# A change to a kernel

A Trainium2 kernel in raw Bass. Each change is traced through the code before it is run; then its result is given, and at the end why.

## The inputs

From the reference program:

~~~python
D_MODEL = 1024
BATCH = 1
SEQ = 2048
DEPTH = 1
D_MIX = D_MODEL
D_POOL = D_MIX // 2
D_SGU = D_MIX - D_POOL
POOL_WINDOWS = (2, 4, 8, 16)
N_POOL_GROUPS = len(POOL_WINDOWS)
POOL_GROUP = D_POOL // N_POOL_GROUPS
N_SGU_HEADS = 4
SGU_HEAD = D_SGU // N_SGU_HEADS
CHUNK = 128
SPLITS = (D_POOL, 2 * D_POOL, 2 * D_POOL + D_SGU, 2 * D_POOL + 2 * D_SGU)
D_IN_PROJ = 2 * D_POOL + 3 * D_SGU
DEEPNORM_ALPHA = (2.0 * DEPTH) ** 0.25
DEEPNORM_BETA = (8.0 * DEPTH) ** -0.25
LN_EPS = 1e-5
kernel_name = "hybrid_pool_sgu_deepnorm_adaln"
_drawn_inputs = setup_inputs
def setup_inputs(seed: int = 0) -> dict:
    key = jax.random.key(seed)
    ks = jax.random.split(key, 16)
    f32 = jnp.float32
    x = jax.random.normal(ks[0], (BATCH, SEQ, D_MODEL), f32)
    c = jax.random.normal(ks[1], (BATCH, D_MODEL), f32)
    w_ada = jax.random.normal(ks[2], (DEPTH, D_MODEL, 3 * D_MODEL), f32) * (0.5 * D_MODEL ** -0.5)
    b_ada = jax.random.normal(ks[3], (DEPTH, 3 * D_MODEL), f32) * 0.02
    w_in = jax.random.normal(ks[4], (DEPTH, D_MODEL, D_IN_PROJ), f32) * D_MODEL ** -0.5
    w_pool = jax.random.normal(ks[5], (DEPTH, N_POOL_GROUPS, POOL_GROUP, POOL_GROUP), f32) * POOL_GROUP ** -0.5
    pool_scale = 1.0 + 0.1 * jax.random.normal(ks[6], (DEPTH, D_POOL), f32)
    sgu_ln_g = 1.0 + 0.1 * jax.random.normal(ks[7], (DEPTH, N_SGU_HEADS, SGU_HEAD), f32)
    sgu_ln_b = 0.02 * jax.random.normal(ks[8], (DEPTH, N_SGU_HEADS, SGU_HEAD), f32)
    w_sgu = jax.random.normal(ks[9], (DEPTH, N_SGU_HEADS, CHUNK, CHUNK), f32) * CHUNK ** -0.5
    b_sgu = 1.0 + 0.1 * jax.random.normal(ks[10], (DEPTH, N_SGU_HEADS, CHUNK), f32)
    w_out = jax.random.normal(ks[11], (DEPTH, D_MIX, D_MODEL), f32) * (D_MIX ** -0.5 * DEEPNORM_BETA)
    ln_g = 1.0 + 0.1 * jax.random.normal(ks[12], (DEPTH, D_MODEL), f32)
    ln_b = 0.02 * jax.random.normal(ks[13], (DEPTH, D_MODEL), f32)
    return {"x": x, "c": c, "w_ada": w_ada, "b_ada": b_ada, "w_in": w_in,
            "w_pool": w_pool, "pool_scale": pool_scale, "sgu_ln_g": sgu_ln_g,
            "sgu_ln_b": sgu_ln_b, "w_sgu": w_sgu, "b_sgu": b_sgu, "w_out": w_out,
            "ln_g": ln_g, "ln_b": ln_b}
def setup_inputs(seed=0):
    import zlib
    import numpy as np
    out = dict(_drawn_inputs(seed))
    spreads = {}
    factors = {'b_ada': 8.0,
     'pool_scale': 8.0,
     'sgu_ln_g': 8.0,
     'sgu_ln_b': 64.0,
     'b_sgu': 8.0,
     'ln_b': 2.772}
    for name, (base, spread) in spreads.items():
        noise = np.random.default_rng([zlib.crc32(name.encode()), seed]).standard_normal(out[name].shape)
        drawn = base * np.exp(spread * noise) if base else spread * noise
        out[name] = __import__('jax').numpy.asarray(drawn.astype(out[name].dtype))
    for name, factor in factors.items():
        out[name] = (out[name] * factor).astype(out[name].dtype)
    return out
~~~

## The kernel

This version passes the check below. Parts that the changes do not touch are left out, as marked.

~~~python
from contextlib import ExitStack
import concourse.bass as bass
from concourse import mybir
ALU = mybir.AluOpType
ACT = mybir.ActivationFunctionType
F32 = mybir.dt.float32
F32R = mybir.dt.float32r
P = 128
T = 512
TILES = T // P
G = 4
WINDOWS = (2, 4, 8, 16)
# ... lines 13 to 21 left out
MOD_COLS = 16
POOL_AFTER = (7, 10, 14, 18)
SGU_AFTER = (8, 10, 14, 17)
MIX_IN = (9, 11, 15, 19)
YS_IN = (10, 12, 16, 20)
FIRST_POOL_AFTER = (8, 11, 14, 18)
FIRST_SGU_AFTER = (10, 11, 14, 17)
FIRST_MIX_IN = (11, 12, 15, 19)
FIRST_YS_IN = (11, 12, 16, 20)
EARLY = (0, 4, 5, 6, 1, 2, 3, 7)
EARLY_CHANNEL = (4, 5, 6)
EARLY_LANDING = {0: 2, 4: 0, 5: 1, 6: 3, 1: 2, 2: 0, 3: 1, 7: 3}
FIRST_LOOP = 8
LAST_SPLITS_IN = {18: (20,), 19: (21, 22), 20: (23, 24, 25, 26, 27)}
LAST_ORDER = ((0, 0, (0, 1, 2)), (1, 0, (0, 1, 2)), (0, 0, (3,)), (1, 0, (3,)), (0, 1, (0, 1, 2, 3)),
              (1, 1, (0, 1, 2, 3)), (2, 0, (0, 1, 2, 3)), (2, 1, (0, 1, 2, 3)), (3, 0, (0, 1, 2, 3)))
LAST_DONE = ((0, 0), (1, 0), (0, 1), (1, 1), (2, 0), (2, 1), (3, 0), (3, 1), (3, 2))
# ... lines 39 to 52 stand in the diff
        self.sem, self.per_chunk, self.n = sem, per_chunk, per_chunk
    def begin(self, chunk):
        assert self.n == self.per_chunk
        self.chunk, self.n = chunk, 0
    def then(self, eng, instruction):
        self.n += 1
        instruction.then_inc(self.sem, 1)
        eng.wait_ge(self.sem, self.chunk * self.per_chunk + self.n)
def hybrid_layer(nc, x, x_channels, w_units, mod_units, vectors, b_gate, ln_g, ln_b, b_sgu, w_pool, w_sgu, out):
    D = x.shape[1]
    KT = D // P
    HALF = D // 2
    CHUNKS = x.shape[0] // T
    ALPHA = 2.0 ** 0.25
    assert D == 1024 and KT == 8 and CHUNKS >= 3 and UNITS % S_SLOTS == 0
    x_tiles = x.rearrange("(c j p) d -> c j p d", j=TILES, p=P)
    out_tiles = out.rearrange("(c j p) d -> c j p d", j=TILES, p=P)
    token_rows = nc.dram_tensor("token_rows", [2, T], F32).ap()
    with ExitStack() as ctx:
        def sb(name, shape, dt=F32):
            return ctx.enter_context(nc.sbuf_tensor(name, shape, dt))
        def sem(name):
            return ctx.enter_context(nc.semaphore(name))
        hH, hL = sb("h_high", [P, KT, T], F32R), sb("h_low", [P, KT, T], F32R)
        yH, yL = sb("y_high", [P, KT, T], F32R), sb("y_low", [P, KT, T], F32R)
        wF = sb("w_float", [P, F_SLOTS, 1024])
        wH, wL = sb("w_high", [P, S_SLOTS, 1024], F32R), sb("w_low", [P, S_SLOTS, 1024], F32R)
# ... lines 80 to 82 left out
        gv = sb("v_gelu", [P, TILES, T])
        wS, mS = sb("w_spare", [P, 1024]), sb("mod_spare", [P, 2, 1024])
        meanB, rstdB = sb("x_mean_rows", [P, T])[:, :], sb("x_rstd_rows", [P, T])[:, :]
# ... lines 86 to 89 left out
        X = sb("xa", [P, HALO + T])
        S = [sb("sum_a", [P, HALO + T]), sb("sum_b", [P, HALO + T])]
        hF = [s[:, HALO:] for s in S]
        halo = sb("xa_halo", [P, G, HALO])
        pH, pL = sb("pooled_high", [P, T], F32R), sb("pooled_low", [P, T], F32R)
        tanh = sb("tanh", [P, T])
        sga, sgb = sb("gate_a", [P, T]), sb("gate_b", [P, T])
        ug = sb("u_gelu", [P, T])
        mixed = sb("mixed", [P, T])
        yP = sb("y_pool", [P, T])
# ... lines 100 to 102 left out
        csilu = sb("c_silu", [P, KT])
# ... lines 104 to 115 left out
        macc = gv
# ... lines 117 to 119 left out
        xT = xn.rearrange("p j d -> p (j d)").rearrange("p (k t) -> p k t", t=T)
        wpF, bsguB, wsN = sgb, mixed, yP
        bgate_row = wS[0:1, :]
        A = ctx.enter_context(nc.psum_tensor("bank_a", [P, 4, T], F32))
        B = ctx.enter_context(nc.psum_tensor("bank_b", [P, 4, T], F32))
# ... lines 125 to 131 left out
        wsgu_landed, bgate_landed = sem("wsgu_landed"), sem("b_gate_landed")
        const_ready, ident_zero, mask_ready = sem("const_ready"), sem("ident_zero"), sem("mask_ready")
        x_rstd, v_rstd, z_rstd = sem("x_rstd_ready"), sem("v_rstd_ready"), sem("z_rstd_ready")
        w_high, w_low = sem("w_high_ready"), sem("w_low_ready")
# ... lines 136 to 138 left out
        mod_multiplied, mod_used = sem("mod_unit_used_by_tensor"), sem("mod_unit_used_by_vector")
        gate_added = sem("gate_unit_added")
        mod_summed, mod_ready = sem("mod_summed"), sem("mod_ready")
# ... lines 142 to 150 left out
        x_stats, x_ready, x_turned = sem("x_stats_ready"), sem("x_norm_ready"), sem("x_turned")
        h_high, h_low, h_full = sem("h_high_ready"), sem("h_low_ready"), sem("h_float_ready")
        x_last = sem("x_norm_ready_by_vector")
        v_gelu, v_stats, v_norm = sem("v_gelu_ready"), sem("v_stats_ready"), sem("v_norm_ready")
# ... lines 155 to 169 left out
        def wait(eng, s, value):
            if not isinstance(value, int) or value > 0:
                eng.wait_ge(s, value)
# ... lines 173 to 177 left out
        def places(first):
            if first:
# ... lines 180 to 189 left out
        def mod_column(k):
            return k + 1 if k < SINGLE else 3 + k // 2
        def w_of(c, n):
            if isinstance(c, int) and c == 0 and n in EARLY:
# ... lines 194 to 197 left out
        def m_slot(m):
            n = m_sem(m)
            return z[:, n, :] if n < TILES else (lngB[:, :], lnbB[:, :], mS[:, 0, :], mS[:, 1, :])[n - TILES]
# ... lines 201 to 205 left out
        def _(sp):
            def load_w(c, n):
                wait(sp, w_low, c * UNITS + n - F_SLOTS + 1)
                sp.dma_start(wF[:, n % F_SLOTS, :], w_units[n % UNITS]).then_inc(w_landed[n % F_SLOTS], 16)
            def load_m(m):
                before = m - M_SLOTS
                if before in PE_MODS:
                    sp.wait_ge(mod_multiplied, PE_MODS.index(before) + 1)
                elif before >= 0:
                    sp.wait_ge(mod_used, DVE_MODS.index(before) + 1)
                sp.dma_start(m_slot(m), mod_units[m]).then_inc(m_landed[m_sem(m)], 16)
            sp.dma_start(vec_rows[:, :], vectors).then_inc(vec_landed, 16)
            def load_early(unit):
                i = EARLY_LANDING[unit]
                held = [u for u in EARLY[:EARLY.index(unit)] if EARLY_LANDING[u] == i]
                if held:
# ... lines 222 to 229 stand in the diff
            load_m(3)
            load_early(4)
            load_m(4)
            load_m(5)
            load_early(5)
            load_early(6)
            load_m(6)
            load_m(7)
            load_early(1)
            for m in range(8, 12):
                load_m(m)
            load_early(2)
            sp.dma_start(wsN[:, :].rearrange("p (h s) -> p h s", h=G),
                         w_sgu.rearrange("h t s -> t h s")).then_inc(wsgu_landed, 16)
            sp.dma_start(wpF[:, :].rearrange("p (g d) -> p g d", g=G),
                         w_pool.rearrange("g c d -> c g d")).then_inc(small_landed, 16)
            sp.dma_start(bsguB[:, :], b_sgu.broadcast_to([P, G * P])).then_inc(small_landed, 16)
            for m in range(12, MOD_COLS):
# ... lines 248 to 255 stand in the diff
                        load_w(c, n + 2 * AHEAD)
                    if last and 6 <= n < 6 + 4:
                        sp.wait_ge(h_high, CHUNKS * KT)
                        sp.dma_start(xn[:, n - 6, :], w_units[IN_UNITS + 4 + n - 6]).then_inc(last_landed[n - 6], 16)
                    if first and n == 14:
# ... lines 261 to 272 stand in the diff
                        sp.dma_start(out_tiles[c - 1, j], z[:, j, :]).then_inc(z_stored[j], 16)
                    if not last and 6 <= n < 6 + TILES:
                        j = n - 6
                        sp.wait_ge(h_high, (c + 1) * KT)
                        sp.dma_start(xn[:, j, :], x_tiles[c + 1, j]).then_inc(xn_landed[j], 16)
                    if not last and n == 16:
                        sp.wait_ge(x_rstd, (c + 2) * TILES)
                        sp.dma_start(token_rows[0].rearrange("(j p) -> p j", p=P), xmv[:, :, 0],
                                     allow_slow_non_contiguous=True)\
                            .then_inc(rows_stored, 16)
                        sp.dma_start(token_rows[1].rearrange("(j p) -> p j", p=P), xrs[:, :],
                                     allow_slow_non_contiguous=True)\
                            .then_inc(rows_stored, 16)
                        for i in range(TILES):
                            sp.dma_start(xT[:, 2 * i:2 * i + 2, :], x_channels[c + 1][:, 2 * i:2 * i + 2, :])\
                                .then_inc(xT_landed[i], 16)
                    if not last and n == 17:
                        sp.wait_ge(rows_stored, (c + 1) * 32)
                        for r, rows in enumerate((meanB, rstdB)):
                            sp.dma_start(rows, token_rows[r:r + 1, :].broadcast_to([P, T]))\
                                .then_inc(token_rows_landed, 16)
                    if 17 <= n < 17 + TILES:
                        j = n - 17
                        if first:
                            sp.wait_ge(gate_added, GATE_UNITS + 1)
                            sp.wait_ge(gate_summed, 2)
                        else:
                            sp.wait_ge(z_stored[j], c * 16)
                        sp.dma_start(z[:, j, :], x_tiles[c, j]).then_inc(z_landed[j], 16)
            run_chunks(sp, chunk)
            for j in range(TILES - 1):
                sp.wait_ge(z_ready, (CHUNKS - 1) * TILES + j + 1)
                sp.dma_start(out_tiles[CHUNKS - 1, j], z[:, j, :]).then_inc(z_stored[j], 16)
            for half in range(2):
                cut = slice(half * HALF, (half + 1) * HALF)
                sp.wait_ge(tail_halves, half + 1)
                sp.dma_start(out_tiles[CHUNKS - 1, TILES - 1][:, cut], z[:, TILES - 1, cut])\
                    .then_inc(z_stored[TILES - 1], 16)
            for j in range(TILES):
                sp.wait_ge(z_stored[j], (CHUNKS + (j == TILES - 1)) * 16)
        @block.gpsimd
        def _(pool):
# ... lines 315 to 342 left out
            def chunk(c, first, last):
                if not first:
# ... lines 345 to 356 left out
        def _(act):
            def early_high(unit):
                i = EARLY_LANDING[unit]
                nth = sum(1 for u in EARLY[:EARLY.index(unit) + 1] if EARLY_LANDING[u] == i)
                act.wait_ge(early_landed[i], nth * 16)
                nc.scalar.activation(early_w(unit)[0], early_float(unit), ACT.Copy).then_inc(w_high, 1)
            def split_high(c, n):
                wait(act, unit_done, c * UNITS + n - S_SLOTS + 1)
                before = sum(1 for u in EARLY if EARLY_LANDING[u] == n % F_SLOTS) - len(EARLY) // F_SLOTS
                act.wait_ge(w_landed[n % F_SLOTS], (c * (UNITS // F_SLOTS) + n // F_SLOTS + 1 + before) * 16)
                nc.scalar.activation(wH[:, n % S_SLOTS, :], wF[:, n % F_SLOTS, :], ACT.Copy).then_inc(w_high, 1)
            def h_evacuate(c, k):
                shift, scale = modc[:, k // 2, k % 2:k % 2 + 1], modc[:, k // 2, 2 + k % 2:3 + k % 2]
                if isinstance(c, int) and c == 0:
                    act.wait_ge(x_turned, k + 1)
                    act.wait_ge(mod_ready, mod_column(k))
                    wait(act, h_low, k - 1)
                    bank = B[:, early_bank(k), :]
                    nc.scalar.activation(hH[:, k, :], bank, ACT.Identity, bias=shift, scale=scale).then_inc(h_high, 1)
                    nc.scalar.activation(hF[k % 2], bank, ACT.Identity, bias=shift, scale=scale).then_inc(h_full, 1)
                else:
# ... lines 378 to 381 left out
                    nc.scalar.activation(hH[:, k, :], xT[:, k, :], ACT.Identity, bias=shift, scale=scale)\
                        .then_inc(h_high, 1)
            act.wait_ge(vec_turned, 1)
            nc.scalar.activation(cols[:, :], B[:, 3, 0:V_ROWS], ACT.Copy).then_inc(vec_ready, 1)
            act.wait_ge(vec_ready, 1)
            nc.scalar.activation(ctanh[:, :], cols[:, V_C:V_C + KT], ACT.Tanh, scale=0.5).then_inc(c_tanh, 1)
            for j in range(TILES - 1):
                act.wait_ge(x_offset, j + 1)
                nc.scalar.activation(xn[:, j, :], xn[:, j, :], ACT.Identity, bias=xoff[:, j:j + 1],
                                     scale=xrs[:, j:j + 1]).then_inc(x_ready, 1)
# ... lines 392 to 412 left out
            nc.scalar.activation(wt[:, :], B[:, 3, :], ACT.Copy).then_inc(wt_ready, 1)
# ... lines 414 to 417 left out
            nc.scalar.activation(X[:, HALO:], B[:, 0, :], ACT.Copy).then_inc(xa_copied, 1)
            split_high(0, FIRST_LOOP)
            act.wait_ge(unit_done, V_UNITS + 2)
            nc.scalar.activation(tanh[:, :], B[:, 1, :], ACT.Tanh, scale=0.5).then_inc(ga_tanh, 1)
            act.wait_ge(unit_done, V_UNITS + 3)
            nc.scalar.activation(ug[:, :], B[:, 2, :], ACT.Gelu).then_inc(u_gelu, 1)
# ... lines 424 to 426 left out
            def chunk(c, first, last):
                pool_after, sgu_after, mix_in, ys_in = places(first)
                for n in range(FIRST_LOOP if first else 0, IN_UNITS + 1 if last else UNITS):
# ... lines 430 to 436 left out
                    if n > V_UNITS and g < G:
                        act.wait_ge(unit_done, c * UNITS + n)
                        if step == 0:
                            wait(act, pooled, c * G + g)
                            nc.scalar.activation(X[:, HALO:], B[:, 0, :], ACT.Copy).then_inc(xa_copied, 1)
                        if step == 1:
                            wait(act, gb_gated, c * G + g)
                            nc.scalar.activation(tanh[:, :], B[:, 1, :], ACT.Tanh, scale=0.5).then_inc(ga_tanh, 1)
                            act.wait_ge(pooled, c * G + g + 1)
                            nc.scalar.activation(pH[:, :], S[(g + 1) % 2][:, HALO:], ACT.Copy).then_inc(p_high, 1)
                        if step == 2:
                            wait(act, ys_mixed, c * G + g)
                            nc.scalar.activation(ug[:, :], B[:, 2, :], ACT.Gelu).then_inc(u_gelu, 1)
                        if step == 3:
                            act.wait_ge(ga_gated, c * G + g + 1)
                            nc.scalar.activation(tanh[:, :], B[:, 3, :], ACT.Tanh, scale=0.5).then_inc(gb_tanh, 1)
# ... lines 453 to 467 left out
                    if first and n == IN_UNITS - 1:
                        act.wait_ge(gate_summed, 2)
                        for half, bank in enumerate((A[:, 0, :], B[:, 0, :])):
# ... lines 471 to 477 left out
        def _(dve):
            vec = nc.vector
            def early_low(unit):
                dve.wait_ge(w_high, EARLY.index(unit) + 1)
                high, low = early_w(unit)
                vec.tensor_tensor(low, early_float(unit), high.bitcast(F32), ALU.subtract).then_inc(w_low, 1)
            def split_low(c, n):
                dve.wait_ge(w_high, c * UNITS + n + 1)
                vec.tensor_tensor(wL[:, n % S_SLOTS, :], wF[:, n % F_SLOTS, :],
                                  wH[:, n % S_SLOTS, :].bitcast(F32), ALU.subtract).then_inc(w_low, 1)
            def h_split(c, k):
                dve.wait_ge(h_high, c * KT + k + 1)
                if isinstance(c, int) and c == 0:
                    dve.wait_ge(h_full, k + 1)
                vec.tensor_tensor(hL[:, k, :], hF[k % 2], hH[:, k, :].bitcast(F32), ALU.subtract).then_inc(h_low, 1)
# ... lines 493 to 498 left out
            def x_stats_of(c, j):
                dve.wait_ge(xn_landed[j], (c + 1) * 16)
                for h in range(2):
                    last = vec.bn_stats(xst[:, j, h, :], xn[:, j, h * HALF:(h + 1) * HALF])
                aggregate(x_steps, [xmv[:, j, :]], [xst[:, j, :, :].rearrange("p a b -> p (a b)")], last)
                vec.tensor_scalar(xve[:, j:j + 1], xmv[:, j, 1:2], EPS, None, ALU.add).then_inc(x_stats, 1)
            def x_normalise(c, k):
                dve.wait_ge(token_rows_landed, c * 32)
                dve.wait_ge(xT_landed[k // 2], c * 16)
                vec.tensor_tensor(xT[:, k, :], xT[:, k, :], meanB, ALU.subtract).then_inc(x_centred, 1)
                dve.wait_ge(x_centred, (c - 1) * KT + k + 1)
                vec.tensor_tensor(xT[:, k, :], xT[:, k, :], rstdB, ALU.mult).then_inc(xT_ready, 1)
            def mod_sum(m):
                m_wait(dve, m)
                if m < 2 * SINGLE:
                    k, fresh = m // 2, m % 2 == 0 or m - 1 in PE_MODS
                    acc, wide, first_col = macc[:, k // 2, (k % 2) * 2 * P:(k % 2 + 1) * 2 * P], 2 * P, 4 * (m % 2)
                else:
                    fresh, acc, wide, first_col = m % 4 == 0, macc[:, m // 4, :], T, 2 * (m % 4)
                for a in range(1024 // wide):
                    rows, c_col = m_slot(m)[:, a * wide:(a + 1) * wide], csilu[:, first_col + a:first_col + a + 1]
                    if fresh and a == 0:
                        ins = vec.tensor_scalar(acc, rows, c_col, None, ALU.mult)
                    else:
                        ins = vec.scalar_tensor_tensor(out=acc, in0=rows, scalar=c_col, in1=acc,
                                                       op0=ALU.mult, op1=ALU.add)
                    if a < 1024 // wide - 1:
                        setup.then(dve, ins)
                ins.then_inc(mod_used, 1)
                dve.wait_ge(mod_used, DVE_MODS.index(m) + 1)
            setup.begin(0)
            x_steps.begin(0)
            dve.wait_ge(vec_ready, 1)
            dve.wait_ge(c_tanh, 1)
            setup.then(dve, vec.scalar_tensor_tensor(out=csilu[:, :], in0=ctanh[:, :], scalar=1.0,
                                                     in1=cols[:, V_C:V_C + KT], op0=ALU.add, op1=ALU.mult))
            vec.tensor_scalar(csilu[:, :], csilu[:, :], 0.5, None, ALU.mult).then_inc(c_ready, 1)
# ... lines 536 to 541 left out
            def mod_cols_of(i):
                if i == 0:
                    dve.wait_ge(mod_multiplied, 2)
                else:
                    dve.wait_ge(mod_summed, i)
                q, ks = (i // 2, slice(i % 2, i % 2 + 1)) if i < SINGLE else (i - 2, slice(0, 2))
                bias = cols[:, V_SHIFT:V_SHIFT + 2 * KT].rearrange("p (s k) -> p s k", s=2)[:, :, 2 * q:2 * q + 2]
                sums = B[:, 3, :].rearrange("p (s k r) -> p s k r", s=2, k=2)[:, :, :, 0]
                vec.tensor_tensor(modc[:, q, :].rearrange("p (s k) -> p s k", s=2)[:, :, ks], sums[:, :, ks],
                                  bias[:, :, ks], ALU.add).then_inc(mod_ready, 1)
            dve.wait_ge(x_rstd, TILES)
            vec.tensor_scalar(xn[:, TILES - 1, :], xn[:, TILES - 1, :], xmv[:, TILES - 1, 0:1],
                              xrs[:, TILES - 1:TILES], ALU.subtract, ALU.mult).then_inc(x_last, 1)
            mod_cols_of(0)
            early_low(0)
            mod_sum(3)
            h_split(0, 0)
            mod_cols_of(1)
            early_low(4)
            h_split(0, 1)
# ... lines 562 to 591 stand in the diff
                if k == 0:
                    ins = vec.tensor_scalar(gateB[:, :], rows, csilu[:, k:k + 1], None, ALU.mult)
                else:
                    dve.wait_ge(gate_added, k)
                    ins = vec.scalar_tensor_tensor(out=gateB[:, :], in0=rows, scalar=csilu[:, k:k + 1],
                                                   in1=gateB[:, :], op0=ALU.mult, op1=ALU.add)
                ins.then_inc(gate_added, 1)
            def gate_bias():
                dve.wait_ge(bgate_landed, 16)
                dve.wait_ge(gate_added, GATE_UNITS)
                vec.tensor_tensor(gateB[0:1, :], gateB[0:1, :], bgate_row, ALU.add).then_inc(gate_added, 1)
            def small_weights():
                dve.wait_ge(small_high, 2)
# ... lines 605 to 613 stand in the diff
                for h in range(G):
                    cut = slice(h * P, (h + 1) * P)
                    last = vec.scalar_tensor_tensor(out=E[:, h, :], in0=B[:, 3, cut], scalar=halfc[:, 2 * G + h:2 * G + h + 1],
                                                    in1=bsguB[:, cut], op0=ALU.mult, op1=ALU.add)
                last.then_inc(e_ready, 1)
            def pooling(c, g, first):
                w = WINDOWS[g]
                if g == 0 and first:
                    dve.wait_ge(const_ready, 4 + HALO)
                wait(dve, p_low, c * G + g)
                wait(dve, h_low, (c + 1) * KT)
                dve.wait_ge(xa_copied, c * G + g + 1)
                pool_steps.then(dve, vec.tensor_copy(X[:, 0:HALO], halo[:, g, :]))
                src = X
                for level in range(g + 1):
# ... lines 629 to 631 left out
                    pool_steps.then(dve, vec.tensor_tensor(dst[:, lo:], src[:, lo:],
                                                           src[:, lo - shift:HALO + T - shift], ALU.add))
                    src = dst
                dst = S[(g + 1) % 2]
                vec.tensor_copy(halo[:, g, :], X[:, T:])
                mean = vec.scalar_tensor_tensor(out=dst[:, HALO:], in0=src[:, HALO:], scalar=1.0 / w,
                                                in1=X[:, HALO:], op0=ALU.mult, op1=ALU.subtract)
                if first:
# ... lines 640 to 648 left out
            def gate(tanh_ready, gated, out_t, bank, value):
                dve.wait_ge(tanh_ready, value)
                vec.scalar_tensor_tensor(out=out_t[:, :], in0=tanh[:, :], scalar=1.0, in1=B[:, bank, :],
                                         op0=ALU.add, op1=ALU.mult).then_inc(gated, 1)
            def y_pool(c, g):
                dve.wait_ge(pool_done, c * G + g + 1)
                wait(dve, yp_low, c * G + g)
# ... lines 656 to 658 left out
            def sgu_sum(c, g, first):
                dve.wait_ge(sgu_done, c * G + g + 1)
                wait(dve, ys_low, c * G + g)
                if first and g == 0:
# ... lines 663 to 666 left out
                addend = E[:, g:g + 1, :].broadcast_to([P, TILES, P])
# ... lines 668 to 722 left out
            def chunk(c, first, last):
                for steps in (pool_steps, v_steps, z_steps[0]):
                    steps.begin(c)
                if not first:
# ... lines 727 to 729 left out
                pool_after, sgu_after, mix_in, ys_in = places(first)
                if first:
                    first_branches(c)
                for n in range(FIRST_LOOP if first else 0, IN_UNITS + 1 if last else UNITS):
                    if not (last and n in LAST_SPLITS_IN):
                        split_low(c, n + AHEAD)
                    if not first and n < TILES + 1:
                        if n < TILES:
                            if n == 0:
                                dve.wait_ge(unit_done, c * UNITS)
                            z_half(c - 1, n, 1, B, TILES + n)
# ... lines 741 to 747 left out
                    if n > V_UNITS and g < G:
                        if step == 0:
                            pooling(c, g, first)
                        if step == 1:
                            pooled_low(c, g)
                            wait(dve, yp_ready, c * G + g)
                            gate(ga_tanh, ga_gated, sga, 1, c * G + g + 1)
                        if step == 3:
                            if first and g == 0:
                                dve.wait_ge(small_low, 1)
                            wait(dve, ys_ready, c * G + g)
                            gate(gb_tanh, gb_gated, sgb, 3, c * G + g + 1)
                    for g in range(G):
                        if n == pool_after[g] + 1:
                            y_pool(c, g)
                        if n == sgu_after[g] + 1:
                            sgu_sum(c, g, first)
# ... lines 765 to 777 left out
                                split_low(c, unit)
                            else:
                                i = unit - IN_UNITS - 4
                                dve.wait_ge(last_high, i + 1)
                                vec.tensor_tensor(lastL[:, i, :], xn[:, i, :], lastH[:, i, :].bitcast(F32),
                                                  ALU.subtract).then_inc(last_low, 1)
                    if n == V_UNITS + 1:
                        v_norm_of(c, 1)
                        v_stats_of(c, 2)
                        v_stats_of(c, 3)
                        v_norm_of(c, 2)
                        v_norm_of(c, 3)
                    if not last and n in X_CENTRE_IN:
                        for k in X_CENTRE_IN[n]:
# ... lines 792 to 801 stand in the diff
                    if n >= IN_UNITS + 4:
                        j = n - IN_UNITS - 4
                        if j == 0:
                            if first:
                                dve.wait_ge(gate_ready, 2)
                                dve.wait_ge(rows_landed, 32)
                            dve.wait_ge(unit_done, c * UNITS + IN_UNITS + 4)
                        z_half(c, j, 0, A, j)
            run_chunks(dve, chunk)
            z_steps[1].begin(CHUNKS - 1)
            tail_steps.begin(0)
            for nth, (j, half) in enumerate(LAST_DONE[:-3]):
                dve.wait_ge(last_done, nth + 1)
                z_half(CHUNKS - 1, j, half, (A, B)[half], nth)
# ... lines 816 to 819 left out
            for nth in range(len(LAST_DONE) - 3, len(LAST_DONE)):
# ... lines 821 to 823 left out
                bank = (A[:, j, :], B[:, j, 0:QUARTER], A[:, 0, 0:QUARTER])[piece]
# ... lines 825 to 840 left out
        def _(pe):
            mm = nc.tensor.matmul
            def product(bank, wh, wl, mh, ml, start, stop, passes=(0, 1, 2)):
                for n in passes:
                    last = mm(bank, wl if n == 2 else wh, ml if n == 1 else mh, start=start and n == 0,
                              stop=stop and n == 2)
                return last
            def token_unit(w, q, tiles, banks, actH, actL, j_order=range(TILES), parts=(0, 1), passes=(0, 1, 2)):
                for j in j_order:
                    cut = slice(j * P, (j + 1) * P)
                    for a in parts:
                        k, row = tiles[a], slice(a * T, (a + 1) * T)
# ... lines 853 to 858 left out
                    last = product(bank, w[0][:, cut], w[1][:, cut], hH[:, k, :], hL[:, k, :],
                                   start=(k == 0), stop=(k == KT - 1))
                return last
            def turn(k, j):
                return nc.tensor.transpose(B[:, early_bank(k), j * P:(j + 1) * P], xn[:, j, k * P:(k + 1) * P], ident[:, :])
            def turn_x(k):
                if k == 2 or k > 4 and k % 2:
                    pe.wait_ge(h_full, k)
                else:
                    pe.wait_ge(mod_ready, mod_column(k))
                for j in range(TILES):
                    last = turn(k, j)
                last.then_inc(x_turned, 1)
            def mod_own(m):
# ... lines 873 to 880 stand in the diff
                        c_col = csilu[:, 4 * (m % 2) + a:4 * (m % 2) + a + 1]
                        last = mm(B[:, 3, at:at + P], m_slot(m)[:, col:col + P], c_col.broadcast_to([P, P]),
                                  start=(m % 2 == 0 and a == 0 and s == 0), stop=(m == 1 and a == 3),
                                  skip_group_check=True)
                last.then_inc(mod_multiplied, 1)
            def mod_column_of(k):
                wait(pe, mod_ready, k)
                pe.wait_ge(mod_used, DVE_MODS.index(2 * k + 1) + 1)
                for s in range(2):
                    at, col = (2 * s + k % 2) * P, (k % 2) * 2 * P + s * P
                    last = mm(B[:, 3, at:at + P], macc[:, k // 2, col:col + P], ones[:, :],
                              start=(2 * k not in PE_MODS and s == 0), stop=True, skip_group_check=True)
                last.then_inc(mod_summed, 1)
            def mod_columns(q):
                pe.wait_ge(h_full, 2 * q)
# ... lines 896 to 902 stand in the diff
                    mm(A[:, 0, 0:P], ident[:, :], ones[:, :], start=True, stop=True)
            def turn_w_sgu():
                pe.wait_ge(mask_ready, 1)
                pe.wait_ge(h_full, KT)
                for h in range(G):
                    last = nc.tensor.transpose(B[:, 3, h * P:(h + 1) * P], wsN[:, h * P:(h + 1) * P], ident[:, :])
                last.then_inc(wt_turned, 1)
            def sgu_bias():
                pe.wait_ge(wt_ready, 1)
                mm(B[:, 3, :], ones[:, :], wt[:, :], start=True, stop=True).then_inc(e_done, 1)
            def pool_product(c, g):
                pe.wait_ge(p_low, c * G + g + 1)
                pe.wait_ge(v_gelu, (c + 1) * TILES)
                wait(pe, yp_ready, c * G + g - 1)
                product(A[:, g % 2, :], wpH[:, g, :], wpL[:, g, :], pH[:, :], pL[:, :],
                        start=True, stop=True).then_inc(pool_done, 1)
            def sgu_product(c, h):
                pe.wait_ge(v_norm, (c + 1) * TILES)
                wait(pe, ys_summed, c * G + h - 1)
                cut = slice(h * P, (h + 1) * P)
                for j in range(TILES):
                    last = mm(A[:, 2 + h % 2, j * P:(j + 1) * P], gv[:, j, cut], wt[:, cut],
                              start=True, stop=True)
                last.then_inc(sgu_done, 1)
            def early_v(k, passes):
                q = k // 2
                return token_unit(early_w(q), q, (2 * q, 2 * q + 1), A, hH, hL, parts=(k % 2,), passes=passes)
            def early_channel(unit, ks):
                pe.wait_ge(w_low, EARLY.index(unit) + 1)
                pe.wait_ge(h_low, ks[-1] + 1)
                return channel_unit(early_w(unit), B[:, unit - V_UNITS, :], ks)
            def early_high_passes(k):
                pe.wait_ge(h_high, k + 1)
                pe.wait_ge(w_low, EARLY.index(k // 2) + 1)
                early_v(k, (0, 1))
            def early_low_pass(k):
                pe.wait_ge(h_low, k + 1)
                return early_v(k, (2,))
            xa, ga, u = EARLY_CHANNEL
            pe.wait_ge(vec_landed, 16)
            pe.wait_ge(const_ready, 4)
            nc.tensor.transpose(B[:, 3, 0:V_ROWS], vec_rows[:, :], ident[0:V_ROWS, 0:V_ROWS]).then_inc(vec_turned, 1)
            warm(WARM_UP[0])
            pe.wait_ge(x_ready, 1)
# ... lines 947 to 991 stand in the diff
            early_low_pass(4)
            early_channel(xa, (4,))
            early_channel(ga, (4,))
            early_channel(u, (4,))
            early_high_passes(5)
            early_low_pass(5).then_inc(unit_done, 1)
            mod_columns(3)
            early_channel(xa, (5,))
            turn_x(6)
            early_channel(ga, (5,))
            early_channel(u, (5,))
            early_high_passes(6)
            turn_x(7)
            early_low_pass(6)
            early_channel(xa, (6,))
            early_channel(ga, (6,))
            early_channel(u, (6,))
            early_high_passes(7)
            turn_w_sgu()
            early_low_pass(7).then_inc(unit_done, 1)
            early_channel(xa, (7,)).then_inc(unit_done, 1)
            sgu_bias()
            early_channel(ga, (7,)).then_inc(unit_done, 1)
            early_channel(u, (7,)).then_inc(unit_done, 1)
            banks_of_group = ((0, xa_copied), (1, ga_gated), (2, u_gelu), (3, gb_gated))
            def last_block(j, half, i, bank, lo=0, hi=T):
# ... lines 1018 to 1020 left out
                for a, k in enumerate((i, G + i)):
                    row = slice(a * T + lo, a * T + hi)
# ... lines 1023 to 1025 left out
            def last_products(c):
                pe.wait_ge(yp_ready, (c + 1) * G)
                pe.wait_ge(ys_summed, (c + 1) * G)
                for j, half, parts in LAST_ORDER:
# ... lines 1030 to 1032 left out
                    for i in parts:
                        if half == 0 and j == 0:
                            pe.wait_ge(yp_low, c * G + i + 1)
                            pe.wait_ge(ys_low, c * G + i + 1)
                            pe.wait_ge(w_low, c * UNITS + IN_UNITS + i + 1)
                        if half == 1 and j == 0:
                            pe.wait_ge(last_low, i + 1)
                        done = last_block(j, half, i, (A, B)[half][:, j, :])
# ... lines 1041 to 1043 left out
                for lo, bank in ((0, B[:, TILES - 1, 0:QUARTER]), (QUARTER, A[:, 0, 0:QUARTER])):
# ... lines 1045 to 1047 left out
            def chunk(c, first, last):
                pool_after, sgu_after, _, _ = places(first)
                for n in range(V_UNITS + len(EARLY_CHANNEL) if first else 0, IN_UNITS if last else UNITS):
                    w = w_of(c, n)
                    pe.wait_ge(w_low, c * UNITS + n + 1)
                    if n < V_UNITS:
                        if n == 0:
                            wait(pe, z_added, c * 2 * TILES - TILES)
                        pe.wait_ge(h_low, c * KT + 2 * n + 2)
                        token_unit(w, n, (2 * n, 2 * n + 1), A, hH, hL).then_inc(unit_done, 1)
                    elif n < IN_UNITS:
# ... lines 1059 to 1061 left out
                        elif first:
# ... lines 1063 to 1065 left out
                        channel_unit(w, B[:, bank, :]).then_inc(unit_done, 1)
                        if n in pool_after:
                            if first and n == pool_after[0]:
# ... lines 1069 to 1072 left out
                        if first and n == IN_UNITS - 2:
                            pe.wait_ge(gate_added, GATE_UNITS + 1)
                            pe.wait_ge(yp_ready, G - 1)
                            pe.wait_ge(xa_copied, G)
                            for half, bank in enumerate((A[:, 0, :], B[:, 0, :])):
                                cut = slice(half * HALF, (half + 1) * HALF)
                                mm(bank, ones[:, :], gateB[:, cut], start=True, stop=True).then_inc(gate_summed, 1)
                    else:
                        half, q = (n - IN_UNITS) // 4, (n - IN_UNITS) % 4
                        if first and n == IN_UNITS:
# ... lines 1083 to 1092 left out
                        token_unit(w, q, (q, G + q), A if half == 0 else B, yH, yL).then_inc(unit_done, 1)
# ... lines 1094 to 1097 left out
def kernel(x, c, w_ada, b_ada, w_in, w_pool, pool_scale, sgu_ln_g, sgu_ln_b, w_sgu, b_sgu, w_out, ln_g, ln_b):
# ... lines 1099 to 1109 left out
    units = [by_rows(wi[2 * q:2 * q + 2, :, col_v:col_v + T]) for q in range(V_UNITS)]
    for g in range(G):
        units += [by_rows(wi[:, :, col + g * P:col + (g + 1) * P]) for col in (col_xa, col_ga, col_u, col_gb)]
# ... lines 1113 to 1116 left out
    for k in range(SINGLE):
        one = wa[:, :, 0:2, k * P:(k + 1) * P].reshape(kt, P, 2 * P)
        mods += [by_rows(one[4 * r:4 * r + 4]) for r in range(2)]
    for q in range(SINGLE // 2, 4):
        pair = wa[:, :, 0:2, 2 * q * P:2 * (q + 1) * P].reshape(kt, P, T)
# ... lines 1122 to 1126 left out
    arrays = {
        "x": x[0],
        "x_channels": x[0].T.reshape(kt, P, -1, T).transpose(2, 1, 0, 3),
# ... lines 1130 to 1132 left out
        "b_gate": b_ada[:, 2 * d:],
# ... lines 1134 to 1147 left out
~~~

## The check

Each version is built for the chip and then run in the instruction-level simulator with its race detector on. The run must end, and the outputs must be finite and agree with the reference within bounds. A version can fail by a data race, a semaphore race, a deadlock, NaN or inf, wrong values, a read of memory that it has not written, or a refusal by the build. The simulator fills memory that was never written with NaN and refuses most reads of bytes that still belong to an earlier tile.

## Change 1, to the kernel above

~~~diff
--- before.py
+++ after.py
@@ -39,14 +39,12 @@
 QUARTER = 256
 X_STATS_IN = {10: 0, 11: 1, 14: 2, 15: 3}
 X_CENTRE_IN = {19: (0, 1), 20: (2, 3), 21: (4, 5), 22: (6, 7)}
-GATE_LOADS_IN = {4: (20, 21), 5: (22, 23)}
-GATE_SUMS_IN = {8: 4, 9: 5, 12: 6, 13: 7}
 M_SLOTS = 8
 GATE_UNITS = 8
 SINGLE = 4
-PE_MODS = (0, 1, 2, 4)
+PE_MODS = (0, 1, 2, 4, 8)
 DVE_MODS = tuple(m for m in range(MOD_COLS) if m not in PE_MODS)
-WARM_UP = (18, 14)
+WARM_UP = (18, 6)
 V_C, V_SHIFT, V_SCALE, V_PS, V_LG, V_LB, V_ROWS = 0, 8, 16, 24, 28, 32, 36
 class Steps:
     def __init__(self, sem, per_chunk):
@@ -222,8 +220,9 @@
                     sp.wait_ge(w_low, EARLY.index(held[-1]) + 1)
                 sp.dma_start(early_float(unit), w_units[unit]).then_inc(early_landed[i], 16)
             for j in range(TILES):
+                if j == TILES - 1:
+                    load_m(0)
                 sp.dma_start(xn[:, j, :], x_tiles[0, j]).then_inc(xn_landed[j], 16)
-            load_m(0)
             load_m(1)
             load_early(0)
             load_m(2)
@@ -248,8 +247,10 @@
                 load_m(m)
             load_early(3)
             load_early(7)
-            for m in range(MOD_COLS, MOD_COLS + 4):
+            for m in range(MOD_COLS, MOD_COLS + GATE_UNITS):
                 load_m(m)
+            sp.wait_ge(w_low, len(EARLY))
+            sp.dma_start(bgate_row, b_gate).then_inc(bgate_landed, 16)
             def chunk(c, first, last):
                 for n in range(V_UNITS if first else 0, UNITS):
                     if n + 2 * AHEAD < IN_UNITS + 4 or not last:
@@ -261,12 +262,6 @@
                         sp.wait_ge(gate_added, 6)
                         sp.dma_start(lngB[:, :], ln_g.broadcast_to([P, D])).then_inc(rows_landed, 16)
                         sp.dma_start(lnbB[:, :], ln_b.broadcast_to([P, D])).then_inc(rows_landed, 16)
-                    if first and n in GATE_LOADS_IN:
-                        for m in GATE_LOADS_IN[n]:
-                            load_m(m)
-                    if first and n == 6:
-                        sp.wait_ge(w_low, len(EARLY))
-                        sp.dma_start(bgate_row, b_gate).then_inc(bgate_landed, 16)
                     if not first and 2 <= n < 2 + TILES:
                         j = n - 2
                         sp.wait_ge(z_ready, (c - 1) * TILES + j + 1)
@@ -562,30 +557,26 @@
             mod_sum(5)
             early_low(5)
             mod_cols_of(2)
+            early_low(6)
             mod_sum(6)
             h_split(0, 2)
-            early_low(6)
+            early_low(1)
             mod_sum(7)
-            early_low(1)
+            mod_sum(9)
             mod_cols_of(3)
-            mod_sum(8)
-            mod_sum(9)
+            mod_sum(10)
             h_split(0, 3)
-            mod_sum(10)
             mod_sum(11)
-            mod_cols_of(4)
             early_low(2)
             mod_sum(12)
+            mod_cols_of(4)
             mod_sum(13)
             h_split(0, 4)
+            mod_sum(14)
             h_split(0, 5)
-            mod_sum(14)
             mod_sum(15)
-            mod_cols_of(5)
             early_low(3)
-            h_split(0, 6)
             early_low(7)
-            h_split(0, 7)
             def gate_sum(k):
                 m_wait(dve, MOD_COLS + k)
                 rows = m_slot(MOD_COLS + k)
@@ -605,9 +596,17 @@
                 vec.tensor_tensor(wpL[:, :, :].rearrange("p g d -> p (g d)"), wpF[:, :],
                                   wpH[:, :, :].rearrange("p g d -> p (g d)").bitcast(F32), ALU.subtract)\
                     .then_inc(small_low, 1)
+            gate_sum(0)
+            mod_cols_of(5)
+            gate_sum(1)
             small_weights()
-            for k in range(GATE_UNITS // 2):
+            h_split(0, 6)
+            for k in range(2, 5):
                 gate_sum(k)
+            h_split(0, 7)
+            for k in range(5, GATE_UNITS):
+                gate_sum(k)
+            gate_bias()
             def sgu_bias():
                 dve.wait_ge(e_done, 1)
                 dve.wait_ge(small_high, 1)
@@ -792,10 +791,6 @@
                             x_normalise(c + 1, k)
                     if not last and n in X_STATS_IN:
                         x_stats_of(c + 1, X_STATS_IN[n])
-                    if first and n in GATE_SUMS_IN:
-                        gate_sum(GATE_SUMS_IN[n])
-                        if GATE_SUMS_IN[n] == GATE_UNITS - 1:
-                            gate_bias()
                     if not last and IN_UNITS <= n < IN_UNITS + 4:
                         for k in range(2 * (n - IN_UNITS), 2 * (n - IN_UNITS) + 2):
                             h_split(c + 1, k)
@@ -873,8 +868,21 @@
                 k = m // 2
                 pe.wait_ge(vec_ready, 1)
                 pe.wait_ge(c_ready, 1)
-                wait(pe, mod_ready, k)
+                if m < 2 * SINGLE:
+                    wait(pe, mod_ready, k)
+                else:
+                    pe.wait_ge(h_full, m // 2)
                 m_wait(pe, m)
+                if m >= 2 * SINGLE:
+                    for a in range(2):
+                        for i in range(4):
+                            col = a * T + i * P
+                            c_col = csilu[:, 2 * (m % 4) + a:2 * (m % 4) + a + 1]
+                            last = mm(B[:, 3, i * P:(i + 1) * P], m_slot(m)[:, col:col + P],
+                                      c_col.broadcast_to([P, P]), start=(m % 4 == 0 and a == 0 and i == 0), stop=False,
+                                      skip_group_check=True)
+                    last.then_inc(mod_multiplied, 1)
+                    return
                 for a in range(4):
                     for s in range(2):
                         at, col = (2 * s + k % 2) * P, (2 * a + s) * P
@@ -896,7 +904,7 @@
                 pe.wait_ge(mod_used, DVE_MODS.index(4 * q + 3) + 1)
                 for i in range(4):
                     last = mm(B[:, 3, i * P:(i + 1) * P], macc[:, q, i * P:(i + 1) * P], ones[:, :],
-                              start=(i == 0), stop=True, skip_group_check=True)
+                              start=(4 * q not in PE_MODS and i == 0), stop=True, skip_group_check=True)
                 last.then_inc(mod_summed, 1)
             def warm(n):
                 for _ in range(n):
@@ -947,45 +955,44 @@
             turn(0, 0)
             turn(1, 0)
             warm(WARM_UP[1])
+            pe.wait_ge(x_ready, 2)
+            turn(0, 1)
+            turn(1, 1)
             mod_own(0)
-            for j in (1, 2):
-                pe.wait_ge(x_ready, j + 1)
-                turn(0, j)
-                turn(1, j)
+            pe.wait_ge(x_ready, 3)
+            turn(0, 2)
+            turn(1, 2)
             mod_own(1)
             pe.wait_ge(x_last, 1)
             turn(0, TILES - 1).then_inc(x_turned, 1)
             turn(1, TILES - 1).then_inc(x_turned, 1)
-            pe.wait_ge(h_high, 1)
-            pe.wait_ge(w_high, 1)
-            early_v(0, (0,))
             mod_own(2)
+            early_high_passes(0)
             mod_column_of(1)
-            pe.wait_ge(w_low, 1)
-            early_v(0, (1,))
             early_low_pass(0)
             early_high_passes(1)
             turn_x(2)
             early_low_pass(1).then_inc(unit_done, 1)
-            early_channel(xa, (0, 1))
             mod_own(4)
             mod_column_of(2)
+            early_channel(xa, (0, 1))
             early_channel(ga, (0, 1))
             pe.wait_ge(h_full, 3)
             early_channel(u, (0, 1))
+            early_channel(xa, (2,))
+            early_channel(ga, (2,))
             early_high_passes(2)
-            early_channel(xa, (2,))
             mod_column_of(3)
-            early_channel(ga, (2,))
+            early_low_pass(2)
             turn_x(3)
-            early_low_pass(2)
             early_channel(u, (2,))
             early_high_passes(3)
+            mod_own(8)
             early_low_pass(3).then_inc(unit_done, 1)
+            early_channel(xa, (3,))
             mod_columns(2)
-            early_channel(xa, (3,))
+            early_channel(ga, (3,))
             turn_x(4)
-            early_channel(ga, (3,))
             early_channel(u, (3,))
             early_high_passes(4)
             turn_x(5)
~~~

### Trace

1. The hunks in order.
 - Constants: the gate load and sum tables go, `PE_MODS` gains 8, so `DVE_MODS` loses it, and `WARM_UP[1]` is 6.
 - SP start: `load_m(0)` precedes the fourth x tile.
 - SP before the loop: all eight gate units (m = 16..23) and `bgate_row` (in `wS`) are loaded there.
 - SP loop: the former loads go.
 - DVE prologue: `mod_sum(8)` goes; `early_low`, `mod_cols_of` and `h_split` move.
 - DVE prologue end: all `gate_sum` calls and `gate_bias` run there.
 - DVE loop: the gate sums go.
 - `mod_own`: a branch for m >= 8, writing `B[:, 3, :]`, increments `mod_multiplied`.
 - `mod_columns`: start depends on `PE_MODS`.
 - PE prologue: reordered, with `mod_own(8)` added.

2. Counting lists. `DVE_MODS` is (3, 5, 6, 7, 9, 10, 11, 12, 13, 14, 15), and the DVE calls `mod_sum` in that order, so each `DVE_MODS.index(m) + 1` matches the value of `mod_used`. PE calls `mod_own` for 0, 1, 2, 4, 8, in list order. Both counts agree.

3. Slot reuse, with M_SLOTS = 8. Load 8 follows unit 0 (`mod_multiplied` >= 1), load 12 follows unit 4 (>= 4), load 16 follows unit 8 (>= 5). Load 17 waits `mod_used` >= 5, which is unit 9; load 23 waits 11, which is unit 15. No slot is overwritten before its reader is done.

4. Can SP now block the DVE? Its gate loads need `mod_own(8)` and DVE units 9 to 15, all issued before any `gate_sum` on the DVE. The `b_gate` load waits `w_low` >= 8, the last of which is `early_low(7)`, also before `gate_sum(0)`. The x loads of z still wait `gate_added` >= 9, and `ln_g` waits `gate_added` >= 6, after units 20 and 21 have been read. No cycle among these.

5. Bank 3 of B under `mod_own(8)`. It waits `h_full` >= 4. Evacuation of k = 3 waited `mod_ready` >= `mod_column(3)` = 4, so the DVE has read the earlier sums of bank 3, and the fourth transposed block has been evacuated. The first matmul has start=True at a = 0, i = 0, which clears the whole bank's bits, as the Trainium skill's PSUM page states for `first_mm`. The other three column blocks then overwrite, and a = 1 accumulates. Between this and `mod_columns(2)` come an A-bank pass and `early_channel(xa, (3,))`, bank 0 of B. `mod_columns(2)` has 4 * 2 = 8 in `PE_MODS`, hence start=False, and adds `macc[:, 2, :]`. The PSUM half of the sum is sound. Unit 8 uses csilu columns 0 and 1 with rows a * 512, matching `first_col = 2 * (m % 4)`.

6. Who starts the SBUF half, `macc[:, 2, :]`? In `mod_sum`, for m < 8 the flag is `m % 2 == 0 or m - 1 in PE_MODS`, which starts a fresh accumulator where the preceding unit went to PE. For m >= 8 the line is `fresh, acc, wide, first_col = m % 4 == 0, macc[:, m // 4, :], T, 2 * (m % 4)`. The diff leaves it alone.
 - m = 3: 2 is in `PE_MODS`, so fresh is True.
 - m = 5: 4 is in `PE_MODS`, so fresh is True.
 - m = 8, removed: was fresh, a = 0 did `tensor_scalar(acc, rows, c_col, None, ALU.mult)`.
 - m = 9: 9 % 4 = 1, so fresh is False. At a = 0 the DVE runs `scalar_tensor_tensor(out=acc, in0=rows, ..., in1=acc)` on `macc[:, 2, :]`.
 - m = 12: fresh, `macc[:, 3, :]`.

7. Could something else have written those bytes? `macc = gv`, allocated as `gv = sb("v_gelu", [P, TILES, T])`. Units 3, 5, 6, 7 have k = 1, 2, 3, 3, so they write `macc[:, 0, ...]` and `macc[:, 1, ...]` only. The gelu results come to gv only after V units are done, whose h columns 4 and 5 need `mod_cols_of(4)`, which itself needs this sum. The alias lines and the Pool prologue are partly left out; in the printed lines no writer of `gv[:, 2, :]` precedes unit 9. The memory is thus still in its initial NaN fill.

8. Following it: the sum at m = 9 is NaN, units 10 and 11 add to NaN, `mod_columns(2)` multiplies it with `ones` into bank 3, `mod_cols_of(4)` puts NaN in `modc[:, 2, :]`, and `h_evacuate(0, 4)` and `(0, 5)` use it as bias and scale. Later chunks use the same `modc`. All outputs would carry it, and NaN appears on the first DVE instruction of unit 9.

9. Does a deadlock come before it? PE needs x tiles 1 and 2, then `mod_own(0)`, `mod_own(1)`; DVE `mod_cols_of(0)` waits `mod_multiplied` >= 2, then `early_low(0)`. `early_high_passes(0)` waits `w_low` >= 1: met. `mod_column_of(1)` waits `mod_used` >= 1, unit 3. `mod_own(4)` waits `mod_ready` >= 2, given by `mod_cols_of(1)`. `mod_column_of(2)` needs unit 5 (`mod_used` >= 2), which precedes `mod_cols_of(2)`. On the DVE, `early_low` runs 0, 4, 5, 6, 1, matching `EARLY`. `early_channel(xa, (2,))` waits `h_low` >= 3 from `h_split(0, 2)`, whose evacuation needs only `turn_x(2)` and `mod_ready` 3. Unit 9 itself needs its landing, which waits `mod_multiplied` >= 2. It is reached.

10. Later places, briefly. `mod_own(8)` needs `early_high_passes(3)` before it: `h_high` 4 and `w_low` 5, both reachable. `mod_cols_of(4)` waits `mod_summed` 4, from `mod_columns(2)`, needing `mod_used` 7 (unit 11), issued earlier. `small_weights` waits `small_high` 2, whose ACT position is in left-out lines; `h_evacuate(0, 7)` needs only `h_low` 6, already given by `h_split(0, 5)`. That order remains unseen, and it lies after unit 9 anyway.

11. Weighing: the fault of step 6 holds on every schedule, since it is program content and not timing. Its cause is a read of never-written SBUF; no earlier tile owns the bytes, and the simulator supplies NaN there, so the failure should show as NaN on the way. Label G describes the same event, but a non-finite value is the likelier first report. The forecast is that NaN stops the check.

Verdict before the run: it produces NaN or inf (chance of passing: 4 in 100).

### Result

The version read memory that it had not written, or went out of bounds.

~~~text
RuntimeError: Attempt to read data for sbuf tensor v_gelu (id: 18) accessed memory that's uninitialized
~~~

## Trying a fix

Step 6 found this fault: the uninitialized `v_gelu` of the message is `gv`, aliased as `macc`, read by unit 9 through `in1=acc`. The repair must make unit 9 fresh, as `m - 1 in PE_MODS` already does for m < 8; seeding zeros would add a write.

~~~diff
--- before.py
+++ after.py
@@ -510,5 +510,6 @@
                     acc, wide, first_col = macc[:, k // 2, (k % 2) * 2 * P:(k % 2 + 1) * 2 * P], 2 * P, 4 * (m % 2)
                 else:
-                    fresh, acc, wide, first_col = m % 4 == 0, macc[:, m // 4, :], T, 2 * (m % 4)
+                    fresh = m % 4 == 0 or m - 1 in PE_MODS
+                    acc, wide, first_col = macc[:, m // 4, :], T, 2 * (m % 4)
                 for a in range(1024 // wide):
                     rows, c_col = m_slot(m)[:, a * wide:(a + 1) * wide], csilu[:, first_col + a:first_col + a + 1]
~~~

Unit 9 now begins with `tensor_scalar`, which writes all of `macc[:, 2, :]` before any read; units 10 and 11 add to it, and unit 8 reaches bank 3 through `mod_own(8)`. Unit 13 stays an addition, since 12 is not in `PE_MODS`. No semaphore count changes. The remaining risk is a hidden second fault: `small_weights` now precedes `h_split(0, 6)`, and the increments of `small_high` stand in left-out lines. The printed order elsewhere holds, so a pass is likely. Chance of passing: 84 in 100.

The patched version passed the check.

The run confirms the one-term repair and a build without deadlock or race; the patched version was not run on a chip. It cures the fault, adds no wait and gives up no part of the change. The forecast's doubt about `small_high`, which rested on left-out lines, did not come true. No run tested the other hunks alone.

## Why change 1 failed

The rule that decides the case is that an accumulator must be written before it is read. It shows in the code, and the refusal comes from the check. In the passing kernel `mod_sum(8)` protected these lines, since its first instruction wrote the accumulator without reading it.

On a chip (not run) the code would add whatever bytes SBUF held into the shift and scale of h columns 4 and 5, so the outputs would be unreliable.

The trace in hindsight. The cause was right, the predicted form was not. Steps 6 and 7 decided it. Step 8, "the sum at m = 9 is NaN": the run refused the read as uninitialized. Step 11, "the failure should show as NaN on the way": the same refusal. Step 9, evacuation of k = 2 "needs only `turn_x(2)` and `mod_ready` 3": it also waits `h_low` >= 1, which `h_split(0, 0)` gives. Step 10, "needs only `h_low` 6": it also waits `x_turned` >= 8 and `mod_ready` >= 6. Both omissions leave the order intact. Step 9, "PE needs x tiles 1 and 2, then `mod_own(0)`, `mod_own(1)`": `mod_own(0)` comes after tile 1 and before the wait for tile 2; this changes no conclusion. Step 7 rested partly on left-out alias and Pool lines; the message settles that the bytes were unwritten. Step 10's doubt over `small_high` is settled by the patched version's pass.

To carry over. When one unit of an accumulation group moves to another engine, check that the first unit left on the old engine writes its accumulator without reading it, or that an earlier instruction has seeded those bytes with the right start value, such as zeros, in every branch that computes the start flag.
